# A change to a kernel

A Trainium2 kernel in Tile for eight cores. Each change is traced through the code before it is run; then its result is given, and at the end why.

## The inputs

From the reference program:

~~~python
D_MODEL = 1024
BATCH = 1
SEQ = 1024
DEPTH = 1
N_MIXERS = 4
GROUP_WIDTH = D_MODEL // N_MIXERS
N_HEADS = 4
HEAD_DIM = GROUP_WIDTH // N_HEADS
CHUNK = 64
CONV_WIDTH = 4
GLA_RANK = 16
GLA_TAU = 16.0
ROPE_BASE = 10000.0
N_GROUPS = 4
EXPERTS_PER_GROUP = 4
N_EXPERTS = N_GROUPS * EXPERTS_PER_GROUP
TOP_K = 2
D_EXPERT = D_MODEL // 2
ALPHA = (2 * DEPTH) ** 0.25
BETA = (8 * DEPTH) ** -0.25
LN_EPS = 1e-5
NORM_EPS = 1e-6
W = GROUP_WIDTH
IN_SPLITS = (W, W, W, W, W, W, W, W, N_HEADS, N_HEADS, W, W, W, W, GLA_RANK, W, W, W, W)
IN_DIM = 16 * W + 2 * N_HEADS + GLA_RANK
kernel_name = "hybrid_parallel_mixer_moe_block"
_first_inputs = setup_float32
_narrow_inputs = setup_float32
~~~

The reference program's inputs, by name, type and shape, before any split over the cores:

~~~text
x: bfloat16 [1, 1024, 1024]
c: bfloat16 [1, 1024]
ada_w: bfloat16 [1, 1024, 6144]
ada_b: bfloat16 [1, 6144]
w_in: bfloat16 [1, 1024, 4120]
mlstm_conv: bfloat16 [1, 4, 512]
mlstm_gate_b: bfloat16 [1, 8]
gla_w2: bfloat16 [1, 16, 256]
gla_b2: bfloat16 [1, 256]
hgrn_lb: bfloat16 [1, 256]
ret_norm: bfloat16 [1, 256]
mlstm_norm: bfloat16 [1, 256]
gla_norm: bfloat16 [1, 256]
hgrn_norm: bfloat16 [1, 256]
w_out: bfloat16 [1, 1024, 1024]
ln1_g: bfloat16 [1, 1024]
ln1_b: bfloat16 [1, 1024]
router_w: bfloat16 [1024, 16]
router_b: bfloat16 [16]
exp_w1: bfloat16 [1, 16, 1024, 512]
exp_w3: bfloat16 [1, 16, 1024, 512]
exp_w2: bfloat16 [1, 16, 512, 1024]
ln2_g: bfloat16 [1, 1024]
ln2_b: bfloat16 [1, 1024]
~~~

## The kernel

This version passes the check below. Parts that the changes do not touch are left out, as marked.

~~~python
import numpy as np
import ml_dtypes
import concourse.bass as bass
from concourse import mybir
from concourse.kernels.custom_comms.mesh import tile_mesh_allgather_device, tile_mesh_alltoall_device, tile_mesh_einops_device
BF = mybir.dt.bfloat16
F32 = mybir.dt.float32
U16 = mybir.dt.uint16
OP = mybir.AluOpType
AF = mybir.ActivationFunctionType
AX = mybir.AxisListType
G8 = [list(range(8))]
ALPHA = 2.0 ** 0.25
ALL = ("core_a", "core_b", "hbm")
HEAD = ("core_a", "core_b")
def input_shard_spec():
    return {
        "ada_w": (None, None, ALL),
        "ada_b": (None, ALL),
        "gla_w2": (None, None, HEAD),
        "gla_b2": (None, HEAD),
        "ret_norm": (None, HEAD),
# ... lines 23 to 29 left out
BAT = [(0, 4), (4, 6), (6, 8), (8, 10), (10, 11)]
def _tables():
# ... lines 32 to 37 left out
    t["maskb"] = np.tile(m, (1, 4))
# ... lines 39 to 68 left out
    c4 = np.tile(c, (4, 1))
    s4 = np.tile(s, (4, 1))
# ... lines 71 to 87 left out
    t["i11"] = np.tile(np.arange(11), (128, 1)).astype(np.float32)
    t["islot"] = np.tile(np.arange(1408), (128, 1)).astype(np.int16)
    t["bavg"] = np.stack([(p[:, None] // w == p[None, :] // w) / w for w in (2, 4, 8)], 1).astype(np.float32)
    om = np.zeros((128, 5, 11), np.float32)
    of = np.zeros((128, 5), np.float32)
    for b, (b0, b1) in enumerate(BAT):
        w = 8 // (b1 - b0)
        om[p, b, b0 + p % 8 // w] = w
        of[:, b] = p % w
    t["own"] = np.concatenate([om.reshape(128, 55), of], 1)
    sel = np.zeros((8, 15, 128), np.float32)
    for c in range(8):
        sel[c, 7 + c] = 1
    i_ = 0
    for nb in (4, 2, 1):
        for c in range(nb):
            sel[(p % (8 // nb)) * nb + c, i_, p] = 1
            i_ += 1
    t["sel"] = sel.astype(bf)
    t["per"] = per
    pk = {}
    pk["ident"] = t.pop("ident")
    pk["rk"] = np.concatenate([np.concatenate([t["cs"][r % 2].reshape(128, 1024), t["dret"][r // 2], np.pad(t["qret"][r], ((0, 64), (0, 0)))], 1)[None] for r in range(8)])
    pk["cb"] = np.concatenate([t["perm"], t["blk"], t["cenm"], t["tri"], t["alid"].reshape(128, 256), t["maskb"].view(bf)], 1)
    pk["fr"] = np.concatenate([t["per"], t["wret"][np.arange(8) // 2]], 2)
    pk["fc"] = np.concatenate([t["cm"], t["bavg"].reshape(128, 384).astype(np.float32), t["i11"], t["own"]], 1)
    pk["sel"] = t["sel"]
    pk["islot"] = t["islot"]
    t = pk
    return t
def kernel(tc, ins, outs):
# ... lines 119 to 123 left out
    V, S, P, T = nc.vector, nc.scalar, nc.gpsimd, nc.tensor
    tb = {k: nc.inline_tensor(v, name="tb_" + k) for k, v in _tables().items()}
    def act(o, i, f, bias=None, scale=None):
        kw = {}
        if bias is not None:
            kw["bias"] = bias
        if scale is not None:
            kw["scale"] = scale
        return S.activation(o, i, f, **kw)
    def mm(o, l, r, start, stop, sk=False):
        return T.matmul(o, l, r, start=start, stop=stop, skip_group_check=sk)
    def after(a, b):
        tc.add_manual_dep(a.ins, b.ins.name, mybir.DependencyInfo(mybir.DependencyClass.NoSync, mybir.DependencyReason.DATA), reason="engine order")
    def tables(name, *prev):
        t = S.preload_act_table_set(name)
        for p_ in prev:
            after(t, p_)
        return t
    from contextlib import ExitStack
    top = ExitStack()
    with top:
        cst = top.enter_context(tc.sbuf_pool(name="cst", bufs=1))
        ps = top.enter_context(tc.psum_pool(name="ps", bufs=1))
        def pst(name, shape=(128, 512), dt=F32, tag="ps", bufs=4):
            return ps.tile(list(shape), dt, name=name, tag=tag, bufs=bufs)
        def load(name, shape, dt, src, eng=None, pool=None):
            x = (pool or cst).tile(list(shape), dt, name=name)
            (eng or nc.sync).dma_start(out=x[:], in_=src)
            return x
        ident = cst.tile([128, 128], BF, name="ident")
        modc = cst.tile([128, 48], F32, name="modc")
        WO = cst.tile([128, 8, 1024], BF, name="WO", tag="WO", bufs=1)
        W13 = cst.tile([128, 8, 16, 2, 64], BF, name="W13")
        RW = cst.tile([128, 8, 16], BF, name="RW")
        rbt = cst.tile([128, 16], BF, name="rbt")
        xres = cst.tile([128, 1024], BF, name="xres")
        yT = [cst.tile([128, 8, 64], BF, name="yT%d" % a) for a in range(2)]
        yR = [cst.tile([128, 8, 64], BF, name="yR%d" % a) for a in range(2)]
        with tc.sbuf_pool(name="mx", bufs=1) as mx:
            c8 = load("c8", (8, 128), BF, ins["c"][0].rearrange("(k p) -> k p", k=8), pool=mx)
            nc.sync.dma_start(out=ident[:], in_=tb["ident"][:, :])
            ada = mx.tile([128, 8, 768], BF, name="ada", tag="ada")
# ... lines 166 to 168 left out
            xs = mx.tile([128, 4, 1024], BF, name="xs", tag="xs")
            xv = ins["x"][0, bass.ds(half * 512, 512), :].rearrange("(n p) d -> p n d", p=128)
            nc.sync.dma_start(out=xs[:], in_=xv)
            xh = mx.tile([4, 1024], BF, name="xh")
# ... lines 173 to 175 left out
            cwt = mx.tile([128, 4], BF, name="cwt")
            wl = mx.tile([128, 8, 96], BF, name="wl")
# ... lines 178 to 182 left out
            gbt = mx.tile([96, 1], BF, name="gbt")
            nc.gpsimd.dma_start(out=gbt[32:33, :], in_=ins["mlstm_gate_b"][0:1, bass.ds(head, 1)])
            nc.gpsimd.dma_start(out=gbt[64:65, :], in_=ins["mlstm_gate_b"][0:1, bass.ds(head + 4, 1)])
            colb = mx.tile([128, 4], BF, name="colb")
# ... lines 187 to 190 left out
            OFF = [0, 256, 1024, 1280, 512, 1536, 768, 1792, 2056, 3096, 2312, 3352, 2568, 3608, 2824, 3864]
            wi = cst.tile([128, 8, 16, 64], BF, name="wi", tag="wiw2", bufs=1)
            nc.sync.dma_start(out=wl[:, :, 0:16], in_=win[:, :, 3080:3096])
            lnr = cst.tile([8, 4, 128], BF, name="lnr")
            sel = load("sel", (8, 15, 128), BF, tb["sel"][:, :, :])
            rk = mx.tile([128, 2048], BF, name="rk")
            cb = cst.tile([128, 1280], BF, name="cb")
            fc = cst.tile([128, 967], F32, name="fc")
# ... lines 199 to 209 left out
            cm, bavg, i11 = fc[:, 0:512], fc[:, 512:896].rearrange("p (a f) -> p a f", a=3), fc[:, 896:907]
# ... lines 211 to 225 left out
            islot = cst.tile([128, 1408], mybir.dt.int16, name="islot")
            nc.sync.dma_start(out=islot[:], in_=tb["islot"][:, :])
            nc.sync.dma_start(out=rbt[:], in_=ins["router_b"][:].partition_broadcast(128))
            z8 = mx.tile([128, 32], F32, name="z8")
            V.memset(z8[:], 1.0)
            V.memset(z8[:].rearrange("p (c t) -> p c t", t=8)[:, :, 0:1], 0.0)
            rmask = mx.tile([128, 512], BF, name="rmask")
            V.memset(rmask[:], 1.0)
            V.memset(rmask[:].rearrange("p (c t) -> p c t", t=16)[:, :, 0:1], 0.0)
            one1 = cst.tile([1, 128], BF, name="one1")
            V.memset(one1[:], 1.0)
            nones = cst.tile([1, 128], F32, name="nones")
            V.memset(nones[:], -1.0)
            onef = cst.tile([1, 1], F32, name="onef")
            V.memset(onef[:], 1.0)
            zrow = cst.tile([1, 512], BF, name="zrow")
            V.memset(zrow[:], 0.0)
            epsn = cst.tile([128, 1], F32, name="epsn")
            V.memset(epsn[:], 1e-6)
            epsl = cst.tile([128, 1], F32, name="epsl")
            V.memset(epsl[:], 1e-5)
            ones64 = mx.tile([128, 64], BF, name="ones64")
            V.memset(ones64[:], 1.0)
            th = mx.tile([8, 128], F32, name="th")
            ld6 = tables("natural_log_exp_and_others", act(th[:], c8[:], AF.Tanh, scale=0.5))
            cd = mx.tile([8, 128], F32, name="cd")
            V.scalar_tensor_tensor(cd[:], th[:], 1.0, c8[:], OP.add, OP.mult)
            cdb = mx.tile([8, 128], BF, name="cdb")
# ... lines 254 to 256 left out
            condT = mx.tile([128, 8], BF, name="condT")
# ... lines 258 to 263 left out
            mod6 = mx.tile([128, 6], F32, name="mod6")
            V.tensor_copy(mod6[:], pm[:])
            tile_mesh_allgather_device(tc, modc[:].rearrange("p (r j) -> p r j", r=8), mod6[:], "R p f -> S p R f", replica_groups=G8)
            sc1p = mx.tile([128, 8], F32, name="sc1p")
            V.tensor_scalar(sc1p[:], modc[:, 8:16], 1.0, None, OP.add)
            xT = mx.tile([128, 8, 512], BF, name="xT")
# ... lines 270 to 286 left out
            hh = mx.tile([128, 8, 3], F32, name="hh")
            V.tensor_tensor(hh[:], pth[:, :, 0:3], sc1p[:].unsqueeze(2).to_broadcast([128, 8, 3]), OP.mult)
            V.tensor_tensor(hh[:], hh[:], modc[:, 0:8].unsqueeze(2).to_broadcast([128, 8, 3]), OP.add)
            hhb = mx.tile([128, 8, 3], BF, name="hhb")
            V.tensor_scalar(hhb[:], hh[:], per[:, 0:1], None, OP.mult)
            onesq = cst.tile([128, 128], F32, name="onesq")
            V.memset(onesq[:], 1.0)
            onesb = cst.tile([128, 128], BF, name="onesb")
            V.memset(onesb[:], 1.0)
            cols = mx.tile([128, 4], F32, name="cols")
# ... lines 297 to 299 left out
            gb = mx.tile([96, 1], F32, name="gb")
            V.tensor_copy(gb[32:33, :], gbt[32:33, :])
            V.tensor_copy(gb[64:65, :], gbt[64:65, :])
            cwf = mx.tile([128, 4], F32, name="cwf")
            V.tensor_copy(cwf[:], cwt[:])
            dgs = mx.tile([128, 4, 128], BF, name="dgs")
            for k in range(4):
                V.tensor_scalar(dgs[:, k, :], ident[:], cwf[:, k:k + 1], None, OP.mult)
            def proj(name, s0, **kw):
                p_ = pst(name, **kw)
                for k in range(8):
                    mm(p_[:], wi[:, k, s0:s0 + 2, :], hT[:, k, :], k == 0, k == 7)
                return p_
# ... lines 313 to 315 left out
            lrb = mx.tile([16, 512], BF, name="lrb")
            V.tensor_copy(lrb[:], plr[0:16, :])
            irow = mx.tile([1, 512], F32, name="irow")
            act(irow[:], plr[32:33, :], AF.Identity, bias=gb[32:33, :])
            frow = mx.tile([1, 512], F32, name="frow")
            act(frow[:], plr[64:65, :], AF.Identity, bias=gb[64:65, :])
            fa = mx.tile([1, 512], F32, name="fa")
# ... lines 323 to 333 left out
            M0 = mx.tile([1, 512], F32, name="M0", tag="M0")
            V.tensor_tensor_scan(M0[:], arow[:], arow[:], -1e30, OP.max, OP.max)
            mex = mx.tile([128, 8], F32, name="mex")
            V.memset(mex[:], 0.0)
            V.scalar_tensor_tensor(mex[0:1, 0:1], M0[:, 511:512], 0.0, Brow[:, 511:512], OP.max, OP.add)
            mrc = mx.tile([128, 8, 8], F32, name="mrc")
            tile_mesh_allgather_device(tc, mrc[:], mex[:], "R p f -> S p R f", replica_groups=G8)
            minr = mx.tile([1, 1], F32, name="minr")
# ... lines 342 to 346 left out
            lnf = cst.tile([8, 6, 128], BF, name="lnf")
            V.tensor_copy(lnf[:, 0:4, :], lnr[:])
            identf = cst.tile([128, 128], F32, name="identf")
# ... lines 350 to 354 left out
            g1r = cst.tile([128, 1024], BF, name="g1r")
            for hf in range(2):
                pb = pst("pb", tag="pf", bufs=1)
                for q in range(4):
                    mm(pb[:, 128 * q:128 * q + 128], sel[:, 7 + 4 * hf + q, :], lnf[:, 5, :], True, True, True)
                act(g1r[:, 512 * hf:512 * hf + 512], pb[:], AF.Copy)
            g2r = cst.tile([128, 1024], BF, name="g2r")
            for hf in range(2):
                pb = pst("pb", tag="pf", bufs=1)
                for q in range(4):
                    mm(pb[:, 128 * q:128 * q + 128], sel[:, 7 + 4 * hf + q, :], lnf[:, 4, :], True, True, True)
                act(g2r[:, 512 * hf:512 * hf + 512], pb[:], AF.Copy)
            pz = pst("pz", (64, 512))
            mm(pz[:], gw2[:], lrb[:], True, True)
            Z = mx.tile([128, 512], F32, name="Z", tag="tA")
# ... lines 370 to 372 left out
            kB = mx.tile([128, 512], F32, name="kB")
            V.tensor_copy(kB[0:64, :], pKB[0:64, :])
            za = mx.tile([128, 512], F32, name="za", tag="tB")
# ... lines 376 to 382 left out
            lf = mx.tile([128, 512], F32, name="lf", tag="tC")
            V.scalar_tensor_tensor(lf[:], Z[:], 0.0, zl[:], OP.min, OP.subtract)
            ka = mx.tile([128, 512], F32, name="ka", tag="tmp", bufs=2)
# ... lines 386 to 388 left out
            Gc = mx.tile([128, 512], F32, name="Gc")
            V.tensor_tensor_scan(Gc[:], rmask[:], lf[:], 0.0, OP.mult, OP.add)
            G3 = Gc[:].rearrange("p (c t) -> p c t", t=16)
            E2 = mx.tile([128, 512], F32, name="E2", tag="tB")
            V.tensor_tensor(E2[:].rearrange("p (c t) -> p c t", t=16), G3[:, :, 15:16].to_broadcast([128, 32, 16]), G3, OP.subtract)
            E1 = mx.tile([128, 512], F32, name="E1", tag="tA")
            V.tensor_tensor(E1[:].rearrange("p (c t) -> p c t", t=16), G3, G3[:, :, 7:8].to_broadcast([128, 32, 16]), OP.subtract)
            ge = mx.tile([128, 32], F32, name="ge")
            V.tensor_copy(ge[:], G3[:, :, 15:16].rearrange("p c t -> p (c t)"))
            ac = mx.tile([128, 32], F32, name="ac")
            act(ac[:], ge[:], AF.Exp)
            az = mx.tile([128, 32], F32, name="az")
            V.tensor_tensor(az[:], ac[:], z8[:], OP.mult)
            gcum = mx.tile([128, 32], F32, name="gcum")
            V.tensor_tensor_scan(gcum[:], rmask[:, 1:2].to_broadcast([128, 32]), ge[:], 0.0, OP.mult, OP.add)
            V.tensor_tensor(gcum[:], gcum[:], ge[:], OP.subtract)
            dcs = mx.tile([128, 32], F32, name="dcs")
            act(dcs[:], gcum[:], AF.Exp)
            ex = {}
            for nm, src, sc, bi in (("kt", E2, None, None), ("qp", E1, None, per[:, 1:2]), ("kp", E1, -1.0, None), ("qt", Gc, None, per[:, 1:2])):
                e_ = mx.tile([128, 512], F32, name="exqp", tag="tC") if nm == "qp" else src
                act(e_[:], src[:], AF.Exp, bias=bi, scale=sc)
                ex[nm] = e_
            Kt = mx.tile([128, 512], BF, name="Kt")
            V.tensor_tensor(Kt[:], kB[:], ex["kt"][:], OP.mult)
            pQB = proj("pQB", 8)
            qB = mx.tile([128, 512], F32, name="qB")
            act(qB[0:64, :], pQB[0:64, :], AF.Copy)
            tq = mx.tile([128, 512], F32, name="tq", tag="tmp", bufs=2)
# ... lines 418 to 421 left out
            Qp = mx.tile([128, 512], BF, name="Qp")
            V.tensor_tensor(Qp[:], qB[:], ex["qp"][:], OP.mult)
            Kp = mx.tile([128, 512], BF, name="Kp")
            V.tensor_tensor(Kp[:], kB[:], ex["kp"][:], OP.mult)
            Qt = mx.tile([128, 512], BF, name="Qt")
            P.tensor_tensor(Qt[:], qB[:], ex["qt"][:], OP.mult)
            Qi = mx.tile([128, 512], BF, name="Qi")
# ... lines 429 to 432 left out
            rb_ = mx.tile([128, 512], BF, name="rb_", tag="Pm", bufs=2)
# ... lines 434 to 436 left out
            r1 = mx.tile([128, 512], BF, name="r1", tag="Pr", bufs=2)
            V.tensor_tensor(r1[:], rb_[:], cs[:, 0, :], OP.mult)
            r2 = mx.tile([128, 512], BF, name="r2", tag="Pr", bufs=2)
            V.tensor_tensor(r2[:], prr[:], cs[:, 1, :], OP.mult)
            QA = mx.tile([128, 512], BF, name="QA")
            KA = mx.tile([128, 512], BF, name="KA")
# ... lines 443 to 448 left out
            xe = mx.tile([128, 515], BF, name="xe")
            V.tensor_copy(xe[:, 0:3], pMh[:])
            act(xe[:, 3:515], pM[:], AF.Copy)
            Vt = mx.tile([128, 4, 4, 64], BF, name="Vt")
# ... lines 453 to 461 left out
            tcv = mx.tile([128, 512], F32, name="tcv", tag="tmp", bufs=2)
# ... lines 463 to 468 left out
            tga = mx.tile([128, 512], F32, name="tga", tag="tmp", bufs=2)
# ... lines 470 to 472 left out
            gA = mx.tile([128, 512], BF, name="gA")
# ... lines 474 to 476 left out
            tgb = mx.tile([128, 512], F32, name="tgb", tag="tmp", bufs=2)
# ... lines 478 to 480 left out
            gB = mx.tile([128, 512], BF, name="gB")
            after(V.scalar_tensor_tensor(gB[0:64, :], tgb[0:64, :], 1.0, pGB[0:64, :], OP.add, OP.mult), minr_)
            V.tensor_scalar(gB[64:128, :], tgb[64:128, :], 0.5, 0.5, OP.mult, OP.add)
            W2 = cst.tile([128, 8, 1024], BF, name="W2", tag="wiw2", bufs=1)
            nc.sync.dma_start(out=W2[:], in_=ins["exp_w2"][0].rearrange("(a b) f d -> (b f) a d", b=2))
            gAc = mx.tile([128, 512], BF, name="gAc")
            V.tensor_scalar(gAc[0:64, :], gA[0:64, :], cols[0:64, 1:2], None, OP.mult)
            V.tensor_scalar(gAc[64:128, :], rmask[64:128, :], 0.0, cols[64:128, 1:2], OP.mult, OP.add)
            gBc = mx.tile([128, 512], BF, name="gBc")
# ... lines 490 to 495 left out
            for q in range(2):
# ... lines 497 to 500 left out
                PB = mx.tile([128, 512], BF, name="PB%d" % q, tag="PB%d" % q, bufs=1)
# ... lines 502 to 506 left out
            VB = mx.tile([128, 4, 2, 64, 8], BF, name="VB", tag="ada")
            Sb = mx.tile([128, 33, 64], BF, name="Sb", tag="xs")
            vbm = mx.tile([128, 8], BF, name="vbm")
            V.tensor_copy(vbm[:], maskb[:, 15:128:16])
            vbm2 = mx.tile([128, 8], BF, name="vbm2")
            V.tensor_copy(vbm2[:], vbm[:])
            for J in range(4):
# ... lines 514 to 516 left out
                Kw = mx.tile([128, 128], BF, name="KwB", bufs=2)
# ... lines 518 to 524 left out
                azb = mx.tile([128, 64, 8], F32, name="azb", tag="azb", bufs=1)
                act(azb[:], az[:, 8 * J:8 * J + 8].unsqueeze(1).to_broadcast([128, 64, 8]), AF.Copy)
                St = mx.tile([128, 64, 8], F32, name="St", bufs=2)
# ... lines 528 to 540 left out
            sx = mx.tile([128, 2, 72], BF, name="sx")
# ... lines 542 to 545 left out
            Mb = mx.tile([128, 512], F32, name="Mb")
# ... lines 547 to 550 left out
            acol = mx.tile([128, 4], F32, name="acol")
            V.tensor_copy(acol[:], pac[:])
            wj = mx.tile([128, 4], F32, name="wj")
            act(wj[:], acol[:], AF.Exp, bias=Mb[:, 511:512])
            pS = pst("pS", (128, 72))
            for J in range(4):
                pk = pst("pk", (128, 128), BF)
                T.transpose(pk[:], KA[:, 128 * J:128 * J + 128], ident[:])
                Kw = mx.tile([128, 128], BF, name="Kw", bufs=2)
# ... lines 560 to 566 left out
            srx = mx.tile([128, 8, 144], BF, name="srx")
# ... lines 568 to 570 left out
            for J in range(4):
# ... lines 572 to 575 left out
                Pr = mx.tile([128, 512], BF, name="Pr", tag="Pr", bufs=2)
# ... lines 577 to 580 left out
                ag = mx.tile([128, 512], F32, name="ag", bufs=2)
# ... lines 582 to 584 left out
                Pm = mx.tile([128, 512], BF, name="Pm", tag="Pm", bufs=2)
# ... lines 586 to 590 left out
            minb = mx.tile([128, 1], F32, name="minb")
            V.scalar_tensor_tensor(minb[:], pmi[:], -1.0, per[:, 3:4], OP.mult, OP.add)
            Wq = mx.tile([128, 512], F32, name="Wq", tag="tA")
            act(Wq[64:128, :], Mb[64:128, :], AF.Exp, bias=minb[64:128, :])
            qAi = mx.tile([128, 512], BF, name="qAi")
# ... lines 596 to 600 left out
            Fl = mx.tile([128, 512], F32, name="Fl", tag="tB")
            act(Fl[64:128, :], pmb[64:128, :], AF.Exp)
            V.tensor_scalar(Fl[64:128, :], Fl[64:128, :], 2.0 ** -63, None, OP.max)
            sin = mx.tile([128, 2, 72], BF, name="sin")
            sin_ = V.tensor_scalar(sin[:].rearrange("p a f -> p (a f)"), srx[:, bass.ds(head * 2, 1), :].rearrange("p a f -> p (a f)"), per[:, 0:1], None, OP.mult)
            nrep = mx.tile([128, 64], BF, name="nrep")
# ... lines 607 to 615 left out
            oBs = mx.tile([128, 512], BF, name="oBs", tag="Pm", bufs=2)
            act(oBs[0:64, :], oB[0:64, :], AF.Copy)
            V.tensor_tensor(oBs[64:128, :], oB[64:128, :], gB[64:128, :], OP.mult)
            dd = mx.tile([128, 512], F32, name="dd", tag="tmp", bufs=2)
            act(dd[64:128, :], dn[64:128, :], AF.Abs)
            sqb = mx.tile([128, 512], BF, name="sqb", tag="Pm", bufs=2)
# ... lines 622 to 627 left out
            rsb = mx.tile([128, 512], F32, name="rsb", tag="tmp", bufs=2)
            after(act(rsb[:], pvb[:], AF.Ln, bias=epsn[:]), ld6)
            act(rsb[:], rsb[:], AF.Exp, scale=-0.5)
            oAs = mx.tile([128, 512], BF, name="oAs", tag="Pr", bufs=2)
            V.tensor_copy(oAs[0:64, :], oA[0:64, :])
            og = mx.tile([128, 512], F32, name="og", tag="tA")
# ... lines 634 to 637 left out
            sq = mx.tile([128, 512], BF, name="sq", tag="Pr", bufs=2)
            act(sq[:], pmn[:], AF.Square)
            tB = mx.tile([128, 512], BF, name="tB", tag="PB1", bufs=1)
# ... lines 641 to 645 left out
            rs = mx.tile([128, 512], F32, name="rs", tag="tmp", bufs=2)
            after(act(rs[:], pvr[:], AF.Ln, bias=epsn[:]), ld6)
            act(rs[:], rs[:], AF.Exp, scale=-0.5)
            tA = mx.tile([128, 512], F32, name="tA", tag="tB")
# ... lines 650 to 655 left out
        with tc.sbuf_pool(name="tk", bufs=1, reuse_waits="tile") as tk:
# ... lines 657 to 664 left out
            ln1r = tk.tile([128, 2, 1024], BF, name="ln1r")
# ... lines 666 to 670 left out
            hA = cst.tile([128, 8], F32, name="hA")
            hC = cst.tile([128, 8], F32, name="hC")
            s2p = cst.tile([128, 8], F32, name="s2p")
# ... lines 674 to 678 left out
            hCb = cst.tile([128, 8], BF, name="hCb")
            V.tensor_copy(hCb[:], hC[:])
            RWf = cst.tile([128, 8, 16], F32, name="RWf")
            V.tensor_copy(RWf[:], RW[:])
            RWs = cst.tile([128, 8, 16], BF, name="RWs")
# ... lines 684 to 687 left out
            rbias = cst.tile([1, 16], F32, name="rbias")
            V.tensor_copy(rbias[:], prb[:])
            st = tk.tile([128, 2, 6], F32, name="st")
            for hf in range(2):
                V.bn_stats(st[:, hf, :], rr[hf][:])
            mv = tk.tile([128, 2], F32, name="mv")
            V.bn_aggr(mv[:], st[:].rearrange("p a b -> p (a b)"))
            rs_ = tk.tile([128, 1], F32, name="rs_")
            after(act(rs_[:], mv[:, 1:2], AF.Ln, bias=epsl[:]), ld6)
            act(rs_[:], rs_[:], AF.Exp, scale=-0.5)
            nmr = tk.tile([128, 1], F32, name="nmr")
            V.scalar_tensor_tensor(nmr[:], mv[:, 0:1], -1.0, rs_[:], OP.mult, OP.mult)
            xn = tk.tile([128, 1024], BF, name="xn")
            V.tensor_scalar(xn[:, 0:512], rr[0][:], mv[:, 0:1], rs_[:], OP.subtract, OP.mult)
            act(xn[:, 512:1024], rr[1][:], AF.Identity, bias=nmr[:], scale=rs_[:])
            hx = tk.tile([128, 8, 128], BF, name="hx")
# ... lines 704 to 712 left out
            x1 = tk.tile([128, 1024], BF, name="x1")
            xg = nc.dram_tensor("xg", [1024, 1024], BF, kind="Internal")
# ... lines 715 to 717 left out
            x1g = nc.dram_tensor("x1g", [1024, 1024], BF, kind="Internal")
# ... lines 719 to 722 left out
            mxl = tk.tile([128, 1], F32, name="mxl")
            V.tensor_reduce(mxl[:], plg[:], AX.X, OP.max, negate=True)
            pe = tk.tile([128, 16], F32, name="pe")
            sm = tk.tile([128, 1], F32, name="sm")
            sil_ = tables("silu_and_others", S.activation(pe[:], plg[:], AF.Exp, bias=mxl[:], accum_out=sm[:]))
            V.reciprocal(sm[:], sm[:])
            pb_ = tk.tile([128, 4, 4], F32, name="pb_")
            pbf = pb_[:].rearrange("p a b -> p (a b)")
            V.tensor_scalar(pbf, pe[:], sm[:], None, OP.mult)
            sl_ = tk.tile([128, 4, 4], F32, name="sl_")
            V.tensor_tensor(sl_[:].rearrange("p a b -> p (a b)"), pbf, rbt[:], OP.add)
            hi = tk.tile([128, 4, 2], F32, name="hi")
            lo = tk.tile([128, 4, 2], F32, name="lo")
            V.tensor_tensor(hi[:], sl_[:, :, 0:2], sl_[:, :, 2:4], OP.max)
            V.tensor_tensor(lo[:], sl_[:, :, 0:2], sl_[:, :, 2:4], OP.min)
            t1 = tk.tile([128, 4], F32, name="t1")
            u1 = tk.tile([128, 4], F32, name="u1")
            u2 = tk.tile([128, 4], F32, name="u2")
# ... lines 741 to 744 left out
            gs = tk.tile([128, 4], F32, name="gs")
            V.tensor_tensor(gs[:], t1[:], u1[:], OP.add)
            gm = tk.tile([128, 1], F32, name="gm")
            V.tensor_reduce(gm[:], gs[:], AX.X, OP.max)
            eq = tk.tile([128, 5], F32, name="eq")
# ... lines 750 to 752 left out
            ing = tk.tile([128, 4], F32, name="ing")
            V.tensor_tensor(ing[:], eq[:, 1:5], eq[:, 0:4], OP.subtract)
            wm = tk.tile([128, 4, 4], F32, name="wm")
# ... lines 756 to 758 left out
            ws = tk.tile([128, 1], F32, name="ws")
            V.tensor_reduce(ws[:], wm[:], AX.XY, OP.add)
            V.reciprocal(ws[:], ws[:])
            gt = tk.tile([128, 24], BF, name="gt")
# ... lines 763 to 765 left out
            gall = tk.tile([128, 8, 24], BF, name="gall")
            tile_mesh_allgather_device(tc, gall[:], gt[:], "R p f -> S p R f", replica_groups=G8, stream="ag")
            NT = 11
# ... lines 769 to 774 left out
            nti = tk.tile([128, 4], I32, name="nti")
            V.tensor_scalar(nti[:], pp[:, 8, :], 63.5, 1.0 / 128, OP.add, OP.mult)
            ntf = tk.tile([128, 4], F32, name="ntf")
            V.tensor_copy(ntf[:], nti[:])
            ends = tk.tile([128, 4], F32, name="ends")
            V.tensor_tensor_scan(ends[:], onesq[:, 0:4], ntf[:], 0.0, OP.mult, OP.add)
            base = tk.tile([128, 4], F32, name="base")
            V.tensor_tensor(base[:], ends[:], ntf[:], OP.subtract)
            V.tensor_scalar(base[:], base[:], 128.0, None, OP.mult)
            pos3 = tk.tile([128, 8, 4], F32, name="pos3")
            V.tensor_tensor(pos3[:], pp[:, 0:8, :], base[:].unsqueeze(1).to_broadcast([128, 8, 4]), OP.add)
            V.tensor_tensor(pos3[:], pos3[:], fl, OP.mult)
            pos = tk.tile([128, 8], F32, name="pos")
            V.tensor_reduce(pos[:], pos3[:], AX.X, OP.add)
            gi = tk.tile([128, NT], F32, name="gi")
# ... lines 790 to 792 left out
            gii = tk.tile([128, NT], I32, name="gii")
            V.tensor_copy(gii[:], gi[:])
            oi = tk.tile([128, 2, NT], I32, name="oi")
            ip = tk.tile([128, NT, 2], BF, name="ip")
            g4 = tk.tile([128, NT, 4], F32, name="g4")
            hg = tk.tile([128, NT, 1024], BF, name="hg")
            for j0, j1 in ((0, 2), (2, 6), (6, 11)):
                n = j1 - j0
                OH = tk.tile([128, 8, 640], BF, name="OH", bufs=2)
# ... lines 802 to 807 left out
                gs_ = tk.tile([128, 5, 24], F32, name="gs_", bufs=2)
# ... lines 809 to 811 left out
                ot = tk.tile([128, 5, 2], F32, name="ot", bufs=2)
# ... lines 813 to 821 left out
            own_ = tk.tile([128, 128], BF, name="own_")
            S.copy(own_[:].rearrange("p (q x) -> p q x", x=8), ident[:, bass.ds(pid * 16, 16)].unsqueeze(2).to_broadcast([128, 16, 8]))
            mm(po_[:], own_[:], ip[:], True, True)
            ow = tk.tile([128, NT], F32, name="ow")
            V.tensor_reduce(ow[:], po_[:], AX.X, OP.add)
            ow5 = tk.tile([128, 5, NT], F32, name="ow5")
            V.tensor_tensor(ow5[:], fc[:, 907:962].rearrange("p (b j) -> p b j", b=5), ow[:].unsqueeze(1).to_broadcast([128, 5, NT]), OP.mult)
            owr = tk.tile([128, 5], F32, name="owr")
            V.tensor_reduce(owr[:], ow5[:], AX.X, OP.add)
            oix = tk.tile([128, 5], I32, name="oix")
            V.tensor_tensor(oix[:], owr[:], fc[:, 962:967], OP.add)
            xrs = {}
            for b, (b0, b1) in enumerate(BAT):
                nb = b1 - b0
                xrs[b] = tk.tile([128, nb, 128], BF, name="xr2", tag="xr%d" % b)
                P.indirect_dma_start(out=xrs[b][:].rearrange("p c n -> p (c n)"), out_offset=None, in_=x1g[:, :].rearrange("t (f c) -> (t f) c", c=nb * 128),
                                     in_offset=bass.IndirectOffsetOnAxis(ap=oix[:, b:b + 1].bitcast(mybir.dt.uint32), axis=0))
            LT = {}
            si_ = 0
            for nb in (4, 2, 1):
                LT[nb] = cst.tile([128, 2, nb, 128], BF, name="LT%d" % nb)
# ... lines 843 to 850 left out
            def tr(j):
# ... lines 852 to 854 left out
                if j == b0:
                    ysbs[b] = tk.tile([128, nb, 1024], BF, name="ysb", tag="ysb%d" % nb, bufs=1 if nb == 4 else 2)
                hs = tk.tile([128, 8, 128], BF, name="hs", bufs=3)
# ... lines 858 to 866 left out
            def up(j):
# ... lines 868 to 875 left out
                si = tk.tile([128, 4, 64], F32, name="si", bufs=2)
                act(si[:], ph[:, :, 0, :], AF.Silu)
                V.tensor_tensor(si[:], si[:], g4[:, j, :].unsqueeze(2).to_broadcast([128, 4, 64]), OP.mult)
                aa = tk.tile([128, 4, 64], BF, name="aa", bufs=2)
                V.tensor_tensor(aa[:], si[:], ph[:, :, 1, :], OP.mult)
                st_[j] = (b, gv, aa)
            def down1(j):
                b, gv, aa = st_[j]
                pa = pst("pa", (128, 2, 128), BF, tag="pf", bufs=1)
                for q in range(2):
                    T.transpose(pa[:, q, :], aa[:, 2 * q:2 * q + 2, :].rearrange("p a b -> p (a b)"), ident[:])
                aT = tk.tile([128, 2, 128], BF, name="aT", bufs=2)
                act(aT[:], pa[:], AF.Copy)
                st_[j] = b, gv, aT
            def down2(j):
                b, gv, aT = st_[j]
                b0, b1 = BAT[b]
                nb = b1 - b0
                ysb = ysbs[b]
                py = [pst("py0", tag="oA", bufs=1), pst("py1", tag="oB", bufs=1)]
                for hf in range(2):
                    for q in range(2):
                        mm(py[hf][:], aT[:, q, :], W2[:, bass.ds(gv * 2 + q, 1), 512 * hf:512 * hf + 512], q == 0, q == 1)
                V.tensor_tensor(ysb[:, j - b0, 0:512], py[0][:], g2r[:, 0:512], OP.mult)
                act(ysb[:, j - b0, 512:1024], py[1][:], AF.Copy)
            OA = cst.tile([128, 8, 1024], BF, name="OA", tag="WO", bufs=1)
            za = tk.tile([128, 8, 640], BF, name="za", tag="OH", bufs=2)
            for b, (b0, b1) in enumerate(BAT):
                nb = b1 - b0
                oals[b] = OA[:, 0:4, :] if b == 0 else OA[:, 2 * b + 2:2 * b + 4, :] if b < 3 else tk.tile([128, nb, 1024], BF, name="oal", tag="oal%d" % b, bufs=1)[:]
                if b >= 2:
                    zs[b] = za[:, :, 256 * b - 512:256 * b - 512 + 128 * nb]
            flat = lambda a: a.rearrange("p a b -> p (a b)")
            by8 = lambda a: flat(a).rearrange("p (f m) -> p f m", f=8)
            tail = ExitStack()
            cc = []
            def open_(b):
                cc.append(tail.enter_context(tc.collective(replica_groups=G8, sems=8, stream="tail", shared_outs=[by8(o_) for o_ in oals.values()] + [za[:]])))
            def send(sem, o_, i_, **kw):
                inc = cc[0].remote_dma_broadcast_einops(o_, i_, remote_sem=cc[0].sems[sem], **kw)
                P.push(cc[0].last_trigger)
                cc[0].wait_inc(cc[0].sems[sem], inc, acquire=[o_])
            def reduce_(b):
                nb = BAT[b][1] - BAT[b][0]
                if b < 2:
                    zs[b] = tk.tile([128, nb, 128], BF, name="z", tag="z%d" % nb, bufs=1)
                    tile_mesh_einops_device(tc, flat(zs[b][:]), by8(ysbs[b][:]), reduce="R (S p) f m -> S (p f) m", op=OP.add, sizes={"S": 8, "p": 16, "f": 8}, replica_groups=G8, stream=b)
                else:
                    send(b + 3, zs[b], by8(ysbs[b][:]), rearrange="R (S p) f m -> S (p f) R m", sizes={"S": 8, "p": 16, "f": 8})
            def norm2(b):
# ... lines 926 to 928 left out
                r2 = tk.tile([128, nb, 128], F32, name="r2", tag="r2%d" % nb, bufs=1 if nb == 4 else 2)
                if b >= 2:
                    pz = pst("pzr", (128, nb * 128), tag="acc", bufs=1)
                    for r in range(8):
                        mm(pz[:], ident[:], z[:, r, :], r == 0, r == 7)
                    zr = pz[:]
                    yield
                if b < 2:
                    P.tensor_scalar(fl_(r2[:]), fl_(xr2[:]), ALPHA, None, OP.mult)
                    yield
                    P.tensor_tensor(fl_(r2[:]), fl_(r2[:]), fl_(zs[b][:]), OP.add)
# ... lines 940 to 942 left out
                s6 = tk.tile([128, 6], F32, name="s6", bufs=2)
                V.bn_stats(s6[:], fl_(r2[:]))
                if b >= 2:
                    yield
                mq = tk.tile([128, 2], F32, name="mq", bufs=2)
                V.bn_aggr(mq[:], s6[:])
                if b >= 2:
                    yield
                V.scalar_tensor_tensor(mq[:, 1:2], mq[:, 0:1], mq[:, 0:1], mq[:, 1:2], OP.mult, OP.add)
                yield
                pst2 = pst("pst2", (128, 2), tag="acc", bufs=1)
                mm(pst2[:], bavg[:, (4, 2, 1).index(nb), :], mq[:], True, True)
                if b >= 2:
                    yield
                mn = tk.tile([128, 2], F32, name="mn", bufs=2)
                V.tensor_copy(mn[:], pst2[:])
                if b >= 2:
                    yield
                vr = tk.tile([128, 1], F32, name="vr", bufs=2)
                V.scalar_tensor_tensor(vr[:], mn[:, 0:1], mn[:, 0:1], mn[:, 1:2], OP.mult, OP.subtract)
                if b >= 2:
                    yield
                V.tensor_scalar(vr[:], vr[:], -1.0, 0.0, OP.mult, OP.max)
                if b >= 2:
                    yield
                if b < 2:
                    y = tk.tile([128, 1], F32, name="rq_y", bufs=2)
                    t = tk.tile([128, 1], F32, name="rq_t", bufs=2)
# ... lines 971 to 983 left out
                ob = obs[b] = tk.tile([128, nb, 128], BF, name="ob", tag="ob%d" % nb, bufs=1 if nb == 4 else 2)
# ... lines 985 to 988 left out
            def gather_(b):
                send(b, by8(oals[b]), flat(obs[b][:]), repeat="R (q f) m -> S (R q) f m", sizes={"q": 16, "f": 8})
            def scatter_(b):
                b0, b1 = BAT[b]
                anchor = P.last()
                for j in range(b0, b1):
                    sc = nc.gpsimd.indirect_dma_start(out=out[0], out_offset=bass.IndirectOffsetOnAxis(ap=oi[:, 1, j:j + 1].bitcast(mybir.dt.uint32), axis=0),
                                                 in_=oals[b][:, j - b0], in_offset=None, bounds_check=1023, oob_is_err=False)
                    for p_ in scs:
                        tc.declare_no_dep(sc.ins, p_.ins, reason="each token is in one slot: the rows differ")
                    scs.append(sc)
                    after(sc, anchor)
                P.push(sc)
# ... lines 1002 to 1004 left out
                    def push(self, r):
                        if last and last[0] is not r:
                            after(r, last.pop())
                        last[:] = [r]
                    def last(self):
                        return last[0]
                    def __getattr__(self, n):
                        f = getattr(eng, n)
                        def call(*a, **k):
                            r = f(*a, **k)
                            if hasattr(r, "ins"):
                                self.push(r)
                            return r
                        return call if callable(f) else f
                return Ordered()
            V, S, T, P = ordered(V), ordered(S), ordered(T), ordered(P)
            gens = {}
            def step(b):
                if b not in gens:
                    gens[b] = norm2(b)
                return next(gens[b], gens) is not gens
            def norm(b):
                while step(b):
                    pass
            def both(b):
                while step(b) | step(b + 1):
                    pass
            hooks = {(1, 4): [(step, 0), (step, 1)], (3, 4): [(reduce_, 0)], (5, 4): [(reduce_, 1), (step, 0), (open_, 0)], (6, 2): [(step, 0)], (6, 4): [(step, 1)],
                     (7, "m"): [(step, 0)], (7, 2): [(step, 1), (step, 0)], (7, 4): [(reduce_, 2)],
                     (8, "m"): [(norm, 0), (gather_, 0)], (8, 2): [(step, 1)], (9, "m"): [(norm, 1), (gather_, 1), (scatter_, 0)], (9, 2): [(step, 2)],
                     (9, 4): [(reduce_, 3), (step, 2), (step, 2), (step, 2)],
                     (10, 1): [(step, 2)],
                     (10, 4): [(reduce_, 4), (norm, 2), (gather_, 2), (scatter_, 1)] + [(step, 3)] * 4 + [(both, 3), (scatter_, 2), (gather_, 3), (gather_, 4), (scatter_, 3), (scatter_, 4)]}
            def run(j, w):
                for f_, b in hooks.get((j, w), ()):
                    f_(b)
# ... lines 1041 to 1057 left out
~~~

## The check

Each version is built for the chip and then run in the instruction-level simulator with its race detector on. The run must end, and the outputs must be finite and agree with the reference within bounds. A version can fail by a data race, a semaphore race, a deadlock, NaN or inf, wrong values, a read of memory that it has not written, or a refusal by the build. The simulator fills memory that was never written with NaN and refuses most reads of bytes that still belong to an earlier tile. Tile gives a tile its slot at its first write; tiles of one tag take their slots in the order in which the code first writes them, while other ready work may be reordered; a deadlock over slots is found when the kernel is built.

## Change 1, to the kernel above

~~~diff
--- before.py
+++ after.py
@@ -27,7 +27,7 @@
         "exp_w3": (None, None, None, ALL),
         "exp_w2": (None, None, ALL, None),
     }
-BAT = [(0, 4), (4, 6), (6, 8), (8, 10), (10, 11)]
+BAT = [(0, 2), (2, 4), (4, 6), (6, 8), (8, 10), (10, 11)]
 def _tables():
     bf = ml_dtypes.bfloat16
     t = {}
@@ -87,19 +87,19 @@
     t["tri"] = (p[:, None] < p[None, :]).astype(np.float32).astype(bf)
     t["i11"] = np.tile(np.arange(11), (128, 1)).astype(np.float32)
     t["islot"] = np.tile(np.arange(1408), (128, 1)).astype(np.int16)
-    t["bavg"] = np.stack([(p[:, None] // w == p[None, :] // w) / w for w in (2, 4, 8)], 1).astype(np.float32)
-    om = np.zeros((128, 5, 11), np.float32)
-    of = np.zeros((128, 5), np.float32)
+    t["bavg"] = np.stack([(p[:, None] // w == p[None, :] // w) / w for w in (4, 8)], 1).astype(np.float32)
+    om = np.zeros((128, 6, 11), np.float32)
+    of = np.zeros((128, 6), np.float32)
     for b, (b0, b1) in enumerate(BAT):
         w = 8 // (b1 - b0)
         om[p, b, b0 + p % 8 // w] = w
         of[:, b] = p % w
-    t["own"] = np.concatenate([om.reshape(128, 55), of], 1)
-    sel = np.zeros((8, 15, 128), np.float32)
+    t["own"] = np.concatenate([om.reshape(128, 66), of], 1)
+    sel = np.zeros((8, 11, 128), np.float32)
     for c in range(8):
-        sel[c, 7 + c] = 1
+        sel[c, 3 + c] = 1
     i_ = 0
-    for nb in (4, 2, 1):
+    for nb in (2, 1):
         for c in range(nb):
             sel[(p % (8 // nb)) * nb + c, i_, p] = 1
             i_ += 1
@@ -110,7 +110,7 @@
     pk["rk"] = np.concatenate([np.concatenate([t["cs"][r % 2].reshape(128, 1024), t["dret"][r // 2], np.pad(t["qret"][r], ((0, 64), (0, 0)))], 1)[None] for r in range(8)])
     pk["cb"] = np.concatenate([t["perm"], t["blk"], t["cenm"], t["tri"], t["alid"].reshape(128, 256), t["maskb"].view(bf)], 1)
     pk["fr"] = np.concatenate([t["per"], t["wret"][np.arange(8) // 2]], 2)
-    pk["fc"] = np.concatenate([t["cm"], t["bavg"].reshape(128, 384).astype(np.float32), t["i11"], t["own"]], 1)
+    pk["fc"] = np.concatenate([t["cm"], t["bavg"].reshape(128, 256).astype(np.float32), t["i11"], t["own"]], 1)
     pk["sel"] = t["sel"]
     pk["islot"] = t["islot"]
     t = pk
@@ -192,10 +192,10 @@
             wi = cst.tile([128, 8, 16, 64], BF, name="wi", tag="wiw2", bufs=1)
             nc.sync.dma_start(out=wl[:, :, 0:16], in_=win[:, :, 3080:3096])
             lnr = cst.tile([8, 4, 128], BF, name="lnr")
-            sel = load("sel", (8, 15, 128), BF, tb["sel"][:, :, :])
+            sel = load("sel", (8, 11, 128), BF, tb["sel"][:, :, :])
             rk = mx.tile([128, 2048], BF, name="rk")
             cb = cst.tile([128, 1280], BF, name="cb")
-            fc = cst.tile([128, 967], F32, name="fc")
+            fc = cst.tile([128, 851], F32, name="fc")
             for sl in (10, 11, 8, 9, 0, 1, 2, 3, 4, 5, 12, 13, 6, 7, 14, 15):
                 nc.sync.dma_start(out=wi[:, :, sl, :], in_=win[:, :, bass.ds(head * 64 + OFF[sl], 64)])
                 if sl == 9:
@@ -207,7 +207,7 @@
             perm, blk, cenm, tri = (cb[:, 128 * i_:128 * i_ + 128] for i_ in range(4))
             alid = cb[:, 512:768].rearrange("p (a f) -> p a f", a=2)
             maskb = cb[:, 768:1280].bitcast(U16)
-            cm, bavg, i11 = fc[:, 0:512], fc[:, 512:896].rearrange("p (a f) -> p a f", a=3), fc[:, 896:907]
+            cm, bavg, i11 = fc[:, 0:512], fc[:, 512:768].rearrange("p (a f) -> p a f", a=2), fc[:, 768:779]
             for a, n in enumerate(("ln1_g", "ln1_b", "ln2_g", "ln2_b")):
                 nc.sync.dma_start(out=lnr[:, a, :], in_=ins[n][0].rearrange("(k c) -> k c", k=8))
             nc.sync.dma_start(out=colb[0:64, 1:2], in_=ins["ret_norm"][:, :].rearrange("o p -> p o"))
@@ -356,13 +356,13 @@
             for hf in range(2):
                 pb = pst("pb", tag="pf", bufs=1)
                 for q in range(4):
-                    mm(pb[:, 128 * q:128 * q + 128], sel[:, 7 + 4 * hf + q, :], lnf[:, 5, :], True, True, True)
+                    mm(pb[:, 128 * q:128 * q + 128], sel[:, 3 + 4 * hf + q, :], lnf[:, 5, :], True, True, True)
                 act(g1r[:, 512 * hf:512 * hf + 512], pb[:], AF.Copy)
             g2r = cst.tile([128, 1024], BF, name="g2r")
             for hf in range(2):
                 pb = pst("pb", tag="pf", bufs=1)
                 for q in range(4):
-                    mm(pb[:, 128 * q:128 * q + 128], sel[:, 7 + 4 * hf + q, :], lnf[:, 4, :], True, True, True)
+                    mm(pb[:, 128 * q:128 * q + 128], sel[:, 3 + 4 * hf + q, :], lnf[:, 4, :], True, True, True)
                 act(g2r[:, 512 * hf:512 * hf + 512], pb[:], AF.Copy)
             pz = pst("pz", (64, 512))
             mm(pz[:], gw2[:], lrb[:], True, True)
@@ -824,12 +824,12 @@
             mm(po_[:], own_[:], ip[:], True, True)
             ow = tk.tile([128, NT], F32, name="ow")
             V.tensor_reduce(ow[:], po_[:], AX.X, OP.add)
-            ow5 = tk.tile([128, 5, NT], F32, name="ow5")
-            V.tensor_tensor(ow5[:], fc[:, 907:962].rearrange("p (b j) -> p b j", b=5), ow[:].unsqueeze(1).to_broadcast([128, 5, NT]), OP.mult)
-            owr = tk.tile([128, 5], F32, name="owr")
+            ow5 = tk.tile([128, 6, NT], F32, name="ow5")
+            V.tensor_tensor(ow5[:], fc[:, 779:845].rearrange("p (b j) -> p b j", b=6), ow[:].unsqueeze(1).to_broadcast([128, 6, NT]), OP.mult)
+            owr = tk.tile([128, 6], F32, name="owr")
             V.tensor_reduce(owr[:], ow5[:], AX.X, OP.add)
-            oix = tk.tile([128, 5], I32, name="oix")
-            V.tensor_tensor(oix[:], owr[:], fc[:, 962:967], OP.add)
+            oix = tk.tile([128, 6], I32, name="oix")
+            V.tensor_tensor(oix[:], owr[:], fc[:, 845:851], OP.add)
             xrs = {}
             for b, (b0, b1) in enumerate(BAT):
                 nb = b1 - b0
@@ -838,7 +838,7 @@
                                      in_offset=bass.IndirectOffsetOnAxis(ap=oix[:, b:b + 1].bitcast(mybir.dt.uint32), axis=0))
             LT = {}
             si_ = 0
-            for nb in (4, 2, 1):
+            for nb in (2, 1):
                 LT[nb] = cst.tile([128, 2, nb, 128], BF, name="LT%d" % nb)
                 for c in range(nb):
                     pln = pst("pln", (128, 2, 128), tag="pf", bufs=1)
@@ -853,7 +853,7 @@
                 b0, b1 = BAT[b]
                 nb = b1 - b0
                 if j == b0:
-                    ysbs[b] = tk.tile([128, nb, 1024], BF, name="ysb", tag="ysb%d" % nb, bufs=1 if nb == 4 else 2)
+                    ysbs[b] = tk.tile([128, nb, 1024], BF, name="ysb", tag="ysb%d" % nb, bufs=2)
                 hs = tk.tile([128, 8, 128], BF, name="hs", bufs=3)
                 pT = [pst("pT%d" % q, (128, 4, 128), BF) for q in range(2)]
                 for k in range(8):
@@ -902,22 +902,22 @@
             za = tk.tile([128, 8, 640], BF, name="za", tag="OH", bufs=2)
             for b, (b0, b1) in enumerate(BAT):
                 nb = b1 - b0
-                oals[b] = OA[:, 0:4, :] if b == 0 else OA[:, 2 * b + 2:2 * b + 4, :] if b < 3 else tk.tile([128, nb, 1024], BF, name="oal", tag="oal%d" % b, bufs=1)[:]
-                if b >= 2:
-                    zs[b] = za[:, :, 256 * b - 512:256 * b - 512 + 128 * nb]
+                oals[b] = OA[:, 2 * b:2 * b + 2, :] if b < 4 else tk.tile([128, nb, 1024], BF, name="oal", tag="oal%d" % b, bufs=1)[:]
+                if b >= 3:
+                    zs[b] = za[:, :, 256 * b - 768:256 * b - 768 + 128 * nb]
             flat = lambda a: a.rearrange("p a b -> p (a b)")
             by8 = lambda a: flat(a).rearrange("p (f m) -> p f m", f=8)
             tail = ExitStack()
             cc = []
             def open_(b):
-                cc.append(tail.enter_context(tc.collective(replica_groups=G8, sems=8, stream="tail", shared_outs=[by8(o_) for o_ in oals.values()] + [za[:]])))
+                cc.append(tail.enter_context(tc.collective(replica_groups=G8, sems=9, stream="tail", shared_outs=[by8(o_) for b_, o_ in oals.items() if b_] + [za[:]])))
             def send(sem, o_, i_, **kw):
                 inc = cc[0].remote_dma_broadcast_einops(o_, i_, remote_sem=cc[0].sems[sem], **kw)
                 P.push(cc[0].last_trigger)
                 cc[0].wait_inc(cc[0].sems[sem], inc, acquire=[o_])
             def reduce_(b):
                 nb = BAT[b][1] - BAT[b][0]
-                if b < 2:
+                if b < 3:
                     zs[b] = tk.tile([128, nb, 128], BF, name="z", tag="z%d" % nb, bufs=1)
                     tile_mesh_einops_device(tc, flat(zs[b][:]), by8(ysbs[b][:]), reduce="R (S p) f m -> S (p f) m", op=OP.add, sizes={"S": 8, "p": 16, "f": 8}, replica_groups=G8, stream=b)
                 else:
@@ -926,14 +926,14 @@
                 nb = BAT[b][1] - BAT[b][0]
                 z, xr2, lt = zs.get(b), xrs[b], LT[nb]
                 fl_ = lambda a: a.rearrange("p a b -> p (a b)")
-                r2 = tk.tile([128, nb, 128], F32, name="r2", tag="r2%d" % nb, bufs=1 if nb == 4 else 2)
-                if b >= 2:
+                r2 = tk.tile([128, nb, 128], F32, name="r2", tag="r2%d" % nb, bufs=2)
+                if b >= 3:
                     pz = pst("pzr", (128, nb * 128), tag="acc", bufs=1)
                     for r in range(8):
                         mm(pz[:], ident[:], z[:, r, :], r == 0, r == 7)
                     zr = pz[:]
                     yield
-                if b < 2:
+                if b < 3:
                     P.tensor_scalar(fl_(r2[:]), fl_(xr2[:]), ALPHA, None, OP.mult)
                     yield
                     P.tensor_tensor(fl_(r2[:]), fl_(r2[:]), fl_(zs[b][:]), OP.add)
@@ -942,30 +942,30 @@
                     V.scalar_tensor_tensor(fl_(r2[:]), fl_(xr2[:]), ALPHA, zr, OP.mult, OP.add)
                 s6 = tk.tile([128, 6], F32, name="s6", bufs=2)
                 V.bn_stats(s6[:], fl_(r2[:]))
-                if b >= 2:
+                if b >= 3:
                     yield
                 mq = tk.tile([128, 2], F32, name="mq", bufs=2)
                 V.bn_aggr(mq[:], s6[:])
-                if b >= 2:
+                if b >= 3:
                     yield
                 V.scalar_tensor_tensor(mq[:, 1:2], mq[:, 0:1], mq[:, 0:1], mq[:, 1:2], OP.mult, OP.add)
                 yield
                 pst2 = pst("pst2", (128, 2), tag="acc", bufs=1)
-                mm(pst2[:], bavg[:, (4, 2, 1).index(nb), :], mq[:], True, True)
-                if b >= 2:
+                mm(pst2[:], bavg[:, (2, 1).index(nb), :], mq[:], True, True)
+                if b >= 3:
                     yield
                 mn = tk.tile([128, 2], F32, name="mn", bufs=2)
                 V.tensor_copy(mn[:], pst2[:])
-                if b >= 2:
+                if b >= 3:
                     yield
                 vr = tk.tile([128, 1], F32, name="vr", bufs=2)
                 V.scalar_tensor_tensor(vr[:], mn[:, 0:1], mn[:, 0:1], mn[:, 1:2], OP.mult, OP.subtract)
-                if b >= 2:
+                if b >= 3:
                     yield
                 V.tensor_scalar(vr[:], vr[:], -1.0, 0.0, OP.mult, OP.max)
-                if b >= 2:
+                if b >= 3:
                     yield
-                if b < 2:
+                if b < 3:
                     y = tk.tile([128, 1], F32, name="rq_y", bufs=2)
                     t = tk.tile([128, 1], F32, name="rq_t", bufs=2)
                     i32 = mybir.dt.int32
@@ -981,13 +981,17 @@
                 else:
                     act(vr[:], vr[:], AF.Ln, bias=epsl[:])
                     act(vr[:], vr[:], AF.Exp, scale=-0.5)
-                ob = obs[b] = tk.tile([128, nb, 128], BF, name="ob", tag="ob%d" % nb, bufs=1 if nb == 4 else 2)
+                ob = obs[b] = tk.tile([128, nb, 128], BF, name="ob", tag="ob%d" % nb, bufs=2)
                 yield
                 V.scalar_tensor_tensor(fl_(r2[:]), fl_(r2[:]), mn[:, 0:1], fl_(lt[:, 0]), OP.subtract, OP.mult)
                 yield
                 V.scalar_tensor_tensor(fl_(ob[:]), fl_(r2[:]), vr[:], fl_(lt[:, 1]), OP.mult, OP.add)
             def gather_(b):
-                send(b, by8(oals[b]), flat(obs[b][:]), repeat="R (q f) m -> S (R q) f m", sizes={"q": 16, "f": 8})
+                kw = dict(repeat="R (q f) m -> S (R q) f m", sizes={"q": 16, "f": 8})
+                if b:
+                    send(b, by8(oals[b]), flat(obs[b][:]), **kw)
+                else:
+                    tile_mesh_einops_device(tc, by8(oals[b]), flat(obs[b][:]), replica_groups=G8, stream="tail", **kw)
             def scatter_(b):
                 b0, b1 = BAT[b]
                 anchor = P.last()
@@ -1029,12 +1033,13 @@
             def both(b):
                 while step(b) | step(b + 1):
                     pass
-            hooks = {(1, 4): [(step, 0), (step, 1)], (3, 4): [(reduce_, 0)], (5, 4): [(reduce_, 1), (step, 0), (open_, 0)], (6, 2): [(step, 0)], (6, 4): [(step, 1)],
-                     (7, "m"): [(step, 0)], (7, 2): [(step, 1), (step, 0)], (7, 4): [(reduce_, 2)],
-                     (8, "m"): [(norm, 0), (gather_, 0)], (8, 2): [(step, 1)], (9, "m"): [(norm, 1), (gather_, 1), (scatter_, 0)], (9, 2): [(step, 2)],
-                     (9, 4): [(reduce_, 3), (step, 2), (step, 2), (step, 2)],
-                     (10, 1): [(step, 2)],
-                     (10, 4): [(reduce_, 4), (norm, 2), (gather_, 2), (scatter_, 1)] + [(step, 3)] * 4 + [(both, 3), (scatter_, 2), (gather_, 3), (gather_, 4), (scatter_, 3), (scatter_, 4)]}
+            hooks = {(0, 4): [(step, 0), (step, 1), (step, 2)], (1, 4): [(reduce_, 0)], (2, 4): [(step, 0)], (3, 2): [(step, 0)], (3, 4): [(reduce_, 1)],
+                     (4, "m"): [(step, 0)], (4, 2): [(step, 0)], (4, 4): [(step, 1)], (5, "m"): [(norm, 0), (gather_, 0)], (5, 2): [(step, 1)], (5, 4): [(reduce_, 2), (open_, 0)],
+                     (6, "m"): [(step, 1)], (6, 2): [(step, 1), (scatter_, 0)], (6, 4): [(step, 2)], (7, "m"): [(norm, 1), (gather_, 1)], (7, 2): [(step, 2)], (7, 4): [(reduce_, 3)],
+                     (8, "m"): [(step, 2)], (8, 2): [(step, 2), (scatter_, 1)], (9, "m"): [(norm, 2), (gather_, 2)], (9, 2): [(step, 3)],
+                     (9, 4): [(reduce_, 4), (step, 3), (step, 3), (step, 3)],
+                     (10, 1): [(step, 3)],
+                     (10, 4): [(reduce_, 5), (norm, 3), (gather_, 3), (scatter_, 2)] + [(step, 4)] * 4 + [(both, 4), (scatter_, 3), (gather_, 4), (gather_, 5), (scatter_, 4), (scatter_, 5)]}
             def run(j, w):
                 for f_, b in hooks.get((j, w), ()):
                     f_(b)
~~~

### Trace

1. The hunks, in order.
 - `BAT`: five batches become six, sizes 2,2,2,2,2,1.
 - `_tables`: `bavg` keeps w=4,8; `om`/`of` get 6 rows; `sel` has 11 rows, with the one-hot rows at 3+c.
 - `pk["fc"]`, `sel` load, `fc` tile, `bavg`/`i11` views: the columns move.
 - `g1r`/`g2r`: `sel` index 3 + 4*hf + q.
 - `ow5`, `owr`, `oix`: 6 columns.
 - `LT`: only nb=2,1. `ysb`: tag `ysb2`, always bufs=2.
 - `oals`/`zs`/`open_`: `OA` blocks for b<4, `za` for b>=3, `sems=9`, and `oals[0]` out of `shared_outs`.
 - `reduce_`: the `z2` path (bufs=1) for b<3.
 - `norm2`: thresholds move to 3; `r2` and `ob` always have bufs=2.
 - `gather_`: b=0 goes through `tile_mesh_einops_device`.
 - `hooks`: a new schedule, beginning at (0, 4).

2. Table widths. `fc` is 512 + 256 + 11 + 66 + 6 = 851. The views are 0:512, 512:768, 768:779, 779:845 and 845:851, and they tile it exactly. `sel`: nb=2 uses rows 0 and 1, nb=1 uses row 2, and `g1r`/`g2r` use rows 3 to 10. The largest read is 3 + 4 + 3 = 10, inside 11.

3. Batch arithmetic. For nb=2, w = 8 // 2 = 4; for nb=1, w = 8. `bavg` holds w=4 at index 0 and w=8 at index 1, and `(2, 1).index(nb)` picks 0 and 1. `om[p, b, b0 + p % 8 // w]` reaches b0+1 for pairs and column 10 for the last batch. The gather of `xrs[b]` uses `oix[:, b:b + 1]` for b=0..5, and `oix` has 6 columns. The index side agrees.

4. `oals` and `zs`. `OA[:, 2 * b:2 * b + 2, :]` for b=0..3 covers 0:8 without overlap. For b=3,4,5 `za` starts at 0, 256 and 512, widths 256, 256 and 128, ending at 640. Semaphores: gathers use 1..5 and reductions `send(b + 3, ...)` use 6, 7, 8. With `sems=9` these are in range and distinct.

5. `ysb2`, two slots, b=0..4. Could a third pair be stuck? `ysbs[2]` is first written in `down2(4)`, and `ysbs[0]` is read by `reduce_(0)` at (1, 4). `ysbs[3]` comes at j=6, after `reduce_(1)` at (3, 4). `ysbs[4]` comes at j=8, after `reduce_(2)` at (5, 4). Each earlier reader is issued before the new writer.

6. `z2`, one slot, b=0,1,2. `zs[0]` is read by `P.tensor_tensor(fl_(r2[:]), fl_(r2[:]), fl_(zs[b][:]), OP.add)`, the second trip of `step(0)`, at (2, 4). `zs[1]` is written by `reduce_(1)` at (3, 4). Its reader is the second `step(1)`, at (4, 4), ahead of `reduce_(2)` at (5, 4). The order of calls is consistent, so this tag closes.

7. `r2`: the tag is `"r2%d" % nb`. Before the change, b=0 had its own tag `r24`, and b=1,2,3 shared `r22` with two slots. Now b=0,1,2,3,4 all share `r22`, still two slots. Which batches begin when? `(0, 4): [(step, 0), (step, 1), (step, 2)]` starts three generators together.

8. The first trip of each generator, by hand. `step(0)` reaches `P.tensor_scalar(fl_(r2[:]), fl_(xr2[:]), ALPHA, None, OP.mult)` and yields; that first write takes slot 1 of `r22`. `step(1)` does the same and takes slot 2. `step(2)` has b=2, and `if b < 3:` is true, so it also writes a fresh `r2` on Pool. A third tile needs a slot, and the count is two. It must wait until all accesses of `r2` for b=0 are finished.

9. When does `r2` of b=0 finish? Its later accesses are the `P.tensor_tensor` add at (2, 4), `V.bn_stats`, and the two closing `V.scalar_tensor_tensor` lines, the last of which writes `ob` inside `norm(0)` at (5, "m"). The add at (2, 4) is therefore required before slot 1 can be released.

10. Could the scheduler move that add ahead of the blocked write? By `V, S, T, P = ordered(V), ordered(S), ordered(T), ordered(P)`, the name `P` that `norm2` uses is the ordered wrapper: the generators are first advanced after this line, and `norm2` reads the enclosing name at that time. `push` does `after(r, last.pop())`, so every Pool instruction through it depends on the previous one. Pushed order is scale(0), scale(1), scale(2), then later add(0). So add(0) depends on scale(2), scale(2) waits for slot 1, and slot 1 waits for the last use of `r2` of b=0, which needs add(0)'s result. That is a closed cycle.

11. Could slot 2 help instead? `r2` of b=1 is added to on Pool at (4, 4), which is later in the same chain than scale(2). Both slots depend on Pool work queued behind the blocked write. The name `r2` used in the rope part is in pool `mx` with tag `Pr`, so it lends nothing to `tk`.

12. Is (0, 4) really executed? The lines calling `run(j, w)` are left out. The old table had (1, 4), (3, 4) and (10, 4), and `run` looks up any key by `hooks.get((j, w), ())`. If (0, 4) were never called, the start of b=2 would slip to (6, 4), after `norm(0)`, and this cycle would vanish. That is the one dependence on unseen lines. The printed schedule counts on it: `norm2` for b=0 is stepped at (2, 4) directly after `reduce_(0)`, consistent with the scale already issued.

13. The remaining places, briefly. `ob2` has two slots: `obs[2]` is made in `norm(2)` by (9, "m"), after `gather_(0)` at (5, "m"), so that reader precedes it. `gather_(0)` precedes `open_` at (5, 4) and uses a separate collective on stream `tail`; `shared_outs` excludes b=0 by `if b_`. `scatter_(0)` at (6, 2) reads `oals[0]` after that gather. These steps show no earlier fault. `norm2` and `ordered` are partly left out; the lines in steps 8 to 10 are printed.

14. Weighing. The slot cycle on `r22` follows from three first writes into two slots, with Pool order pinned; no data race or wrong value can precede it, since a cycle over slots is found when the kernel is built. No other change shows a fault. The forecast is a deadlock at build, on the Pool scale of batch 2.

Verdict before the run: it deadlocks (chance of passing: 6 in 100).

### Result

The version deadlocked.

~~~text
concourse.bass_interp.DeadlockException: Deadlock detected!
Tile r2_1558 (needed by I-1559, InstTensorScalarPtr from kernel.py::1018) is waiting for a slot of tag 'r22' of pool 'tk' (bufs=2); all of that tag's slots are held by r2_1554, r2_1556.
If the tiles on a line above must be live at the same time, raise bufs= for their tag or give some of them another tag.
Core 0, ins I-1679, InstTensorTensor from kernel.py::1018 deadlocked waiting for instruction I-1559, InstTensorScalarPtr from kernel.py::1018 to start in instruction I-1679
Core 0, ins I-1728, InstBNStats from kernel.py::1018 deadlocked waiting for instruction I-1679, InstTensorTensor from kernel.py::1018 to complete in instruction I-1728
Core 0, ins I-1743, InstRemoteDMABroadcastHostgenTriggerAnt from custom_comms/mesh.py::135 deadlocked waiting for instruction I-1738, InstTensorTensor from kernel.py::1018 to complete in instruction I-1743
Core 0, ins I-1746, InstRemoteDMABroadcastHostgenTriggerAnt from custom_comms/mesh.py::144 deadlocked waiting for instruction I-1743, InstRemoteDMABroadcastHostgenTriggerAnt from custom_comms/mesh.py::135 to complete in instruction I-1746
Core 0, ins I-1746, InstRemoteDMABroadcastHostgenTriggerAnt from custom_comms/mesh.py::144 deadlocked waiting for instruction I-1738, InstTensorTensor from kernel.py::1018 to complete in instruction I-1746
Core 0, ins I-1747, InstRemoteWaitInc from custom_comms/mesh.py::156 deadlocked waiting for instruction I-1743, InstRemoteDMABroadcastHostgenTriggerAnt from custom_comms/mes
~~~

## Trying a fix

Steps 7 to 11 found this fault: I-1559 is the Pool scale of batch 2, r2_1558 its tile, and r2_1554 and r2_1556 hold both slots of 'r22'. I-1679 is the add of batch 0 queued behind it. The early start of three generators needs a third slot.

~~~diff
--- before.py
+++ after.py
@@ -927,5 +927,5 @@
                 z, xr2, lt = zs.get(b), xrs[b], LT[nb]
                 fl_ = lambda a: a.rearrange("p a b -> p (a b)")
-                r2 = tk.tile([128, nb, 128], F32, name="r2", tag="r2%d" % nb, bufs=2)
+                r2 = tk.tile([128, nb, 128], F32, name="r2", tag="r2%d" % nb, bufs=3 if nb == 2 else 2)
                 if b >= 3:
                     pz = pst("pzr", (128, nb * 128), tag="acc", bufs=1)
~~~

The scales of batches 0, 1 and 2 each get a slot, so the add of batch 0 can follow. Batch 3 starts after norm(0) and batch 4 after norm(1). The r2 tags take 4 KiB per partition, against 5 KiB before the change with r24, so space should hold. The remaining risk is a fault the deadlock hid, most likely around gather_(0) on its own collective before open_, or in a left-out line. Chance of passing: 76 in 100.

The patched version passed the check.

The pass confirms that three slots of `r22` let the build order every instruction; it does not show how the freed order behaves on a chip, where the patched version was not run. The patch cures the fault and keeps the early start of batch 2, at the cost of 1 KiB per partition. No printed place needs the same mend. The message gives no batch numbers; they follow from the call order, in which the add of batch 0 at `(2, 4)` is the next call through `P` after the scale of batch 2.

## Why change 1 failed

The deciding rule is that tiles of one tag share its `bufs` slots, that a tile takes its slot at its first write and that the slot is freed only after the old tile's last use. The check's text gives the first write, the message shows the two shared slots held, and the order comes from the code. Before the change, batch 0 had its own tag `r24`, and batch 2 was first stepped at `(9, 2)`, after `norm(0)` and `norm(1)`, so no third tile of `r22` was wanted early.

On a chip. The build stops while the instructions are being ordered, so no program exists and nothing reaches a chip.

The trace in hindsight. The forecast was right, and by the true cause. Steps 8 and 10 decided it and hold; the message bears out the Pool chain. No other count in the trace was contradicted. Step 10 rests partly on left-out lines of `ordered`, although step 12 calls the callers of `run` "the one dependence on unseen lines". The deadlock fits both readings: `(0, 4)` is executed and the Pool order holds. The trace named no second fault, and the patched version passed with the `ysb2`, `z2` and semaphore lines unchanged.

To carry over. When more tiles come to share a tag, as when batches are resized and the tag is computed from the size, or when one of them is started earlier, count the tiles of that tag whose first write precedes the oldest one's last use, following the call schedule. If `bufs` is smaller, check whether a forced engine order or any other dependency places the releasing instruction behind the blocked write.
